# A change to a kernel

A Trainium2 kernel in raw Bass. Each change is traced through the code before it is run; then its result is given, and at the end why.

## The inputs

From the reference program:

~~~python
D_MODEL = 1024
BATCH = 1
SEQ = 256
DEPTH = 4
CHUNK = 64
N_MIXERS = 3
HEAD_DIM = 64
N_HEADS = D_MODEL // HEAD_DIM
D_FF = -(-8 * D_MODEL // (3 * 256)) * 256
RMS_EPS = 1e-6
ROPE_THETA = 10000.0
RW_DECAY_LORA = max(32, int(round(1.8 * D_MODEL ** 0.5 / 32)) * 32)
RW_AAA_LORA = max(32, int(round(1.8 * D_MODEL ** 0.5 / 32)) * 32)
RW_MV_LORA = max(32, int(round(1.3 * D_MODEL ** 0.5 / 32)) * 32)
RW_GATE_LORA = max(32, int(round(0.6 * D_MODEL ** 0.8 / 32)) * 32)
RW_GN_EPS = HEAD_DIM * 1e-5
SB_QBLOCK = 128
DS_TOPK_MAX = 256
DS_IDX_HEADS = 8
DS_IDX_DIM = 64
DS_QBLOCK = CHUNK
DS_IN_WIDTH = 3 * D_MODEL + DS_IDX_HEADS * DS_IDX_DIM + DS_IDX_DIM + DS_IDX_HEADS
N_RWKV = (DEPTH + 2) // 3
N_SB = (DEPTH + 1) // 3
N_DSA = DEPTH // 3
DEPTH_2 = 2
GRID_W = 64
CTX_LEN = 256
EPS = 1e-6
N_MOD = 9
D_FF_2 = 2816
CONV_A_W = 256
CONV_A_K = 3
SGU_W = 256
SGU_GROUPS = 4
SGU_GROUP_W = SGU_W // SGU_GROUPS
CHUNK_2 = 128
DA_HEADS = 4
DA_HEAD_DIM = 64
CONF_W = 256
def setup_inputs(seed=0):
    out = dict(first_inputs(seed))
    for name, value in second_inputs(seed + 1).items():
        if name != "x":
            out[name + "_2"] = value
    return out
def setup_inputs(seed=0):
    import zlib
    import numpy as np
    out = dict(_drawn_inputs(seed))
    spreads = {}
    factors = {'norm_mix': 3.098,
     'norm_ffn': 3.861,
     'rw_w1': 8.0,
     'rw_w2': 8.0,
     'rw_a0': 3.478,
     'rw_v0': 8.0,
     'rw_v1': 3.573,
     'rw_v2': 3.525,
     'rw_k_k': 5.325,
     'rw_k_a': 3.224,
     'rw_ln_w': 7.197,
     'rw_ln_b': 7.513,
     'ds_q_norm': 8.0,
     'ds_k_norm': 8.0,
     'norm_g_2': 4.588,
     'sgu_b_2': 56.1,
     'lam_p_2': 3.077,
     'subln_g_2': 200.0,
     'conf_db_2': 64.0,
     'conf_ln_g_2': 200.0,
     'conf_ln_b_2': 200.0,
     'final_g_2': 23.686}
    for name, (base, spread) in spreads.items():
        noise = np.random.default_rng([zlib.crc32(name.encode()), seed]).standard_normal(out[name].shape)
        drawn = base * np.exp(spread * noise) if base else spread * noise
        out[name] = jnp.asarray(drawn.astype(out[name].dtype))
    for name, factor in factors.items():
        out[name] = (out[name] * factor).astype(out[name].dtype)
    return out
~~~

## The kernel

This version passes the check below. Parts that the changes do not touch are left out, as marked.

~~~python
from contextlib import ExitStack, contextmanager
import numpy as np
import concourse.bass as bass
import concourse.mybir as mybir
F32 = mybir.dt.float32
F32R = mybir.dt.float32r
ACT = mybir.ActivationFunctionType
ALU = mybir.AluOpType
AX_X = mybir.AxisListType.X
P = 128
S = 256
TT = S // P
D = 1024
C = D // P
H = 16
DH = 64
# ... lines 17 to 19 left out
CHUNK = 64
NCH = S // CHUNK
L_W, L_A, L_G, L_V = 64, 64, 160, 32
# ... lines 23 to 30 left out
RING = 4
# ... lines 32 to 57 left out
    def after(self, eng, sem, n=1):
        have = self.at(eng, sem) + n
        self.start(eng, sem, have)
        if (sem, name_of(eng)) in self.turns:
            i, per = self.turns[sem, name_of(eng)]
            assert have > 0
            return i * per + have
        return have if have > 0 else None
# ... lines 66 to 93 left out
    return Projection(name, C, [(w, 0, 0, 1, 0, operand)], by_chunk=True)
def pair(name, w_a, col_a, kc_a, w_b, col_b, kc_b, n_out, operand_a, operand_b):
    return Projection(name, n_out // P, [(w_a, col_a, 0, kc_a, 0, operand_a), (w_b, col_b, 0, kc_b, 1, operand_b)])
def constants():
# ... lines 98 to 100 left out
    parts = {}
# ... lines 102 to 120 left out
    ang = (np.arange(S, dtype=np.float32)[None, :] * inv[np.arange(P) % half][:, None]).astype(np.float32)
    parts["cos_head"], parts["sin_head"] = np.cos(ang), np.sin(ang)
    inv = (np.float32(10000.0) ** (-np.arange(nf, dtype=np.float32) / np.float32(nf))).astype(np.float32)
    grid = np.stack([np.arange(S) // 64, np.arange(S) % 64]).astype(np.float32)
    d = np.arange(P) % DA_D
    ang = (grid[d // (2 * nf)] * inv[d % nf][:, None]).astype(np.float32)
    parts["cos_axial"], parts["sin_axial"] = np.cos(ang), np.sin(ang)
# ... lines 128 to 141 stand in the diff
        a = np.asarray(a, np.float32)
        at[name] = (n, a.shape[1])
        cols.append(a)
        n += a.shape[1]
    return np.ascontiguousarray(np.concatenate(cols, axis=1)), at
def vector_rows():
    rows, at, n = [], {}, 0
# ... lines 149 to 151 left out
        at[name] = n
# ... lines 153 to 156 left out
    rows, at, n = [], {}, 0
    for name, k in (("conv_a_w_2", CA_K * D2), ("conf_dw_2", CF_K * D2), ("conf_db_2", D2),
                    ("conf_ln_g_2", D2), ("conf_ln_b_2", D2)):
        at[name] = n
# ... lines 161 to 163 left out
def build(nc, a, out, CONST_AT):
# ... lines 165 to 168 left out
    ADA_GROUPS = N_MOD * D // ADA_N
    ADA_FIRST = ADA_GROUPS - 4 * NCH
    ADA_SETS = 3
    with ExitStack() as ctx:
        place = [-(-nc.sbuf_base // 64) * 64]
        def sb(name, cols, dt=F32, at=None):
            off = place[0] if at is None else at
            t = nc.alloc_sbuf_tensor_at(name, [P, cols], dt, offset=off)
            if at is None:
                place[0] += -(-cols * 4 // 64) * 64
            return t
# ... lines 180 to 190 left out
        CTX = sb("CTX", C * S)
# ... lines 192 to 200 left out
        eps = sb("eps", 3)
        STD = sb("STD", S)
        RSTD = sb("RSTD", S)
        silu = [sb(f"silu{i}", S) for i in range(2)]
        hid = sb("hid", S)
# ... lines 206 to 212 stand in the diff
        HL = sb("HL", FC * S, F32R, at=w_at[0] + FC * S * 4)
        OUTH = sb("OUTH", C * S, F32R, at=w_at[7])
        OUTL = sb("OUTL", C * S, F32R, at=w_at[8])
        SQSUM, SQLAST = (sb(f"sq{k}", S, at=w_at[5] + (C // 2 + k) * S * 4) for k in range(2))
        VF = sb("VF", C * S)
        l_at = place[0]
# ... lines 219 to 224 left out
        bank = [ctx.enter_context(nc.psum_tensor(f"bank{i}", [P, 512], F32)) for i in range(8)]
        def const(name):
            o, n = CONST_AT[name]
            return cst[:, o:o + n]
# ... lines 229 to 234 left out
        after, repeat = counts.after, counts.repeat
# ... lines 236 to 277 left out
        dve_step = sem("dve_step")
# ... lines 279 to 295 left out
        scan_in = sem("scan_in")
        gram_ready = sem("gram_ready")
        turned_ready = sem("turned_ready")
        turned_taken = sem("turned_taken")
        gram_taken = sem("gram_taken")
# ... lines 301 to 307 left out
        sol_taken = sem("sol_taken")
        chunk_out = sem("chunk_out")
        state_ready = sem("state_ready")
        y_taken = sem("y_taken")
        side_done = sem("side_done")
# ... lines 313 to 444 left out
        def steps_of(eng, g, per, step, peel=False, last_straight=False):
            full = g.steps // g.body
            first = 1 if peel or any(counts.at(eng, x) < 0 for x in per) else 0
            last = full - (1 if last_straight else 0)
# ... lines 449 to 474 left out
        def sp_direct(sp, name):
# ... lines 476 to 478 left out
            before = sum(x.n_panels for x in order[:order.index(g)] if not x.direct)
            for rnd in range(ADA_GROUPS):
                if rnd == 1:
                    sp.wait_ge(panels_done, before)
# ... lines 483 to 492 left out
        def sp_panels(sp, name):
# ... lines 494 to 496 left out
            def step(s, j):
                for k in range(g.pps):
                    slot = (g.p0 + j * g.pps + k) % RING
                    if behind_direct and isinstance(s, int) and s * g.pps + k < RING:
                        last = int(order[at - 1].name[3:]) * ADA_GROUPS * RING + RING * (ADA_GROUPS - ADA_SETS)
                        sp.wait_ge(direct_used, last + s * g.pps + k + 1)
# ... lines 503 to 518 left out
        def act_round(act, g, q):
            slot, n = (g.p0 + q) % RING, g.panels[q % g.pps][3] * g.width
            act.wait_ge(raw_landed[slot], after(act, raw_landed[slot], 16))
            act.activation(whi[slot][:, 0:n], raw[slot][:, 0:n], ACT.Copy).then_inc(hi_ready, 1)
        def act_panels(act, name, work=None, by_hand=False, then=None):
# ... lines 524 to 561 left out
        def act_prepare(act, host, s):
# ... lines 563 to 575 left out
            if (host, s) in ROOT_AT:
                act.wait_ge(sums_ready, after(act, sums_ready))
                act.activation(STD[:, :], bank[4][:, 0:S], ACT.Sqrt, bias=eps[:, 0:1], scale=1.0 / D).then_inc(std_ready, 1)
# ... lines 579 to 620 left out
        def act_high_parts(act, name, until):
            f = FFN[name]
            for c in range(high_made[0], until):
# ... lines 624 to 635 left out
                act.activation(AH_v[:, c, 0:S], xc, ACT.Copy, scale=f.gain(c)).then_inc(hi_part, 1)
# ... lines 637 to 757 left out
        def take_copy(dve, dst, scale=None):
            def take(s, j, banks):
                o = dst[:, bass.ds(s * S, S)]
                if scale is None:
                    dve.tensor_copy(o, banks[0][:, 0:S]).then_inc(bank_free, 1)
                else:
                    dve.tensor_scalar(o, banks[0][:, 0:S], scale, None, ALU.mult).then_inc(bank_free, 1)
            return take
        def take_tokens(dve, dst):
            def take(s, j, banks):
                for tt in range(TT):
                    dve.tensor_copy(dst[:, tt, bass.ds(s * S, S)], banks[tt][:, 0:S]).then_inc(bank_free, 1)
            return take
        def take_residual(dve, x, gate=None):
            def take(s, j, banks):
                o = x[:, bass.ds(s * S, S)]
                if gate is None:
                    dve.tensor_tensor(o, o, banks[0][:, 0:S], ALU.add).then_inc(bank_free, 1)
# ... lines 776 to 787 left out
        def act_norm(act, x, h=None, shift=None):
# ... lines 789 to 791 left out
            act.activation(STD[:, :], bank[4][:, 0:S], ACT.Sqrt, bias=eps[:, 0:1], scale=1.0 / D).then_inc(std_ready, 1)
            if h is None:
                return
            for c in range(C):
# ... lines 796 to 799 left out
                else:
                    act.activation(o, i, ACT.Copy).then_inc(hi_part, 1)
# ... lines 802 to 848 left out
        def act_ffn(act, name):
# ... lines 850 to 864 left out
            def gate(s, j, k):
                if k == 0 and isinstance(s, int) and s == 0:
                    act.wait_ge(sums_ready, after(act, sums_ready))
                    act.activation(STD[:, :], bank[4][:, 0:S], ACT.Sqrt, bias=eps[:, 0:1], scale=1.0 / D).then_inc(std_ready, 1)
# ... lines 869 to 888 left out
        def dve_ffn_explicit(dve, name):
            hidden = bank[5][:, 0:S]
            def take(s, j, banks):
                dve.wait_ge(silu_ready, after(dve, silu_ready))
                o = bass.ds(s * S, S)
                dve.tensor_tensor(hidden, silu[j % 2][:, :], banks[1][:, 0:S], ALU.mult).then_inc(bank_free, 2)
# ... lines 895 to 901 left out
        def dve_ffn(dve, name):
# ... lines 903 to 914 left out
            def step(s, j):
                banks = [bank[(g.t0 + j * g.tiles + t) % RING] for t in range(g.tiles)]
# ... lines 917 to 920 left out
                dve.tensor_tensor(bank[6][:, b * S:(b + 1) * S], banks[0][:, 0:S], RSTD[:, :], ALU.mult).then_inc(gate_ready, 1)
# ... lines 922 to 924 left out
                dve.tensor_tensor(up, banks[1][:, 0:S], RSTD[:, :], ALU.mult).then_inc(bank_free, 2)
# ... lines 926 to 954 left out
        def act_inverse_root(act, t):
            act.activation(t, t, ACT.Ln).then_inc(act_step, 1)
            act.wait_ge(act_step, after(act, act_step))
            act.activation(t, t, ACT.Exp, scale=-0.5).then_inc(root_ready, 1)
        offset = sb("offset", 4)
        log_probe = sb("log_probe", 1)
# ... lines 961 to 977 stand in the diff
        ADA_VISITS = (0, 3, 6, 9, 12, 15, 18, 20)
        CENTRE = sb("CENTRE", P, at=a_at)
        CENTRED, SPREAD = bank[0:4], bank[4:8]
        FIRST_TILES = 3
        cond = sb("cond", C * 32)
# ... lines 983 to 986 left out
        def lora_parts(layer):
            parts = [("w", RW_XB, lw1, L_W), ("a", RW_XB, la1, L_A)]
# ... lines 989 to 1024 left out
        def pe_lora_out(pe, part, act_known=False):
            name = part[0]
            banks = lora_banks(name)
# ... lines 1028 to 1059 left out
        def act_lora_out(act, part, j):
            name = part[0]
            dst = {"w": RW_CUM, "a": RW_A, "v": RW_XA, "g": RW_G}[name]
            banks = lora_banks(name)
# ... lines 1064 to 1078 left out
        def act_entry(act, layer):
            if layer:
# ... lines 1081 to 1083 left out
                act.activation(STD[:, :], bank[4][:, 0:S], ACT.Sqrt, bias=eps[:, 0:1], scale=1.0 / D).then_inc(std_ready, 1)
            tile = act_panels(act, f"rw{layer}.r", by_hand=True)
            def high(c):
                act.wait_ge(mixed_ready, after(act, mixed_ready))
                act.activation(AH_v[:, c, 0:S], rw_mixed(c), ACT.Copy).then_inc(hi_part, 1)
            for c in range(C):
# ... lines 1090 to 1092 left out
                act.activation(RW_H[:, c * S:(c + 1) * S], rw_h(c), ACT.Copy).then_inc(h_copied, 1)
# ... lines 1094 to 1153 left out
        def dve_take_r(dve, layer):
            dve.wait_ge(panels_done, after(dve, panels_done, C))
            for b in range(RING):
                dve.tensor_copy(RW_R[:, b * 2 * S:(b + 1) * 2 * S], bank[b][:, :]).then_inc(bank_free, 2)
            dve.wait_ge(bank_free, tiles_of(f"rw{layer}.r"))
        def act_rwkv(act, layer):
            j = layer // 3
            parts = lora_parts(layer)
# ... lines 1162 to 1170 left out
            act.wait_ge(lora_in, after(act, lora_in, len(parts)))
            for c in range(C):
                cs, scale = slice(c * S, (c + 1) * S), vec("rw_k_k", j, c)
# ... lines 1174 to 1180 left out
            act.wait_ge(lora_taken, after(act, lora_taken, 8 * len(parts)) - 8)
# ... lines 1182 to 1190 left out
            act.activation(RW_XB[:, :], RW_CUM[:, :], ACT.Exp, scale=DECAY).then_inc(exp_ready, 1)
            act.wait_ge(exp_ready, after(act, exp_ready))
            act.activation(RW_CUM[:, :], RW_CUM[:, :], ACT.Exp, scale=-DECAY).then_inc(exp_ready, 1)
            act.wait_ge(exp_ready, after(act, exp_ready))
            for s in range(4, C):
                tile(s)
            act_ada_rows(act, bank[0], ADA_FIRST)
# ... lines 1198 to 1209 stand in the diff
                        o, i = IT[:, h], banks[0][:, h]
# ... lines 1211 to 1216 stand in the diff
                        for c in (2 * lv - 2, 2 * lv - 1):
                            cs = slice(c * S, (c + 1) * S)
                            op = act.activation(RW_G[:, cs], RW_G[:, cs], ACT.Copy, scale=vec("rw_ln_w", layer // 3, c))
                        if lv == 4:
                            op.then_inc(gate_scaled, 1)
# ... lines 1222 to 1228 stand in the diff
                                   OUT_BANKS[k][:, h].rearrange("p (c t) -> p c t", t=CHUNK),
                                   ACT.Copy).then_inc(y_taken if ch < NCH - 1 else head_in, 1)
                act_ada_place(act, layer // 3, ADA_BANK, ADA_FIRST + 4 * ch, 4)
            out_panels = G[f"rw{layer}.out"]
            pairs = [slice(2 * p * S, 2 * (p + 1) * S) for p in range(4)]
            def squared_pair(p):
                act.wait_ge(centred, after(act, centred))
                act.activation(RW_B[:, pairs[p]], CENTRED[p][:, :], ACT.Square).then_inc(centre_squares, 1)
# ... lines 1237 to 1246 left out
            for p in range(4):
                act.wait_ge(spread_ready, after(act, spread_ready))
                act.activation(SPREAD[p][:, :], SPREAD[p][:, :], ACT.Ln, bias=eps[:, 2:3], scale=1.0 / DH).then_inc(act_step, 1)
            for p in range(4):
                act.wait_ge(act_step, after(act, act_step))
                act.activation(SPREAD[p][:, :], SPREAD[p][:, :], ACT.Exp, scale=-0.5).then_inc(root_ready, 1)
            for p in range(4):
                act.wait_ge(y_gated, after(act, y_gated))
                act.activation(OUTH[:, pairs[p]], SPREAD[p][:, :], ACT.Copy).then_inc(hi_part, 1)
# ... lines 1256 to 1275 left out
        def act_ada_rows(act, ps, groups):
            act.wait_ge(direct_used, after(act, direct_used, RING * groups))
            act.activation(ada_tok[0:32 * groups, :], ps[0:32 * groups, :], ACT.Copy).then_inc(ada_rows, 1)
# ... lines 1279 to 1295 left out
        def pe_scan(pe, layer):
            V = rw_values(layer)
            halves = [[(c, slice(DH * hh, DH * hh + DH)) for c in range(C // 2 * h, C // 2 * (h + 1)) for hh in range(2)]
                      for h in range(2)]
            heads = halves[0] + halves[1]
            visits = [0]
            SIDES = (slice(0, DH), slice(DH, 2 * DH))
            def other(r):
                return SIDES[1 - r.start // DH]
            def fill():
                ch, v = visits[0] // VISITS, visits[0] % VISITS
# ... lines 1307 to 1314 left out
            pe.wait_ge(scan_in, after(pe, scan_in))
            pe.wait_ge(ada_ready, after(pe, ada_ready))
            for ch in range(NCH):
                def tok(t, c, r):
                    return t[r, c * S + ch * CHUNK:c * S + (ch + 1) * CHUNK]
                def sq(t, c, r):
                    return t[r, c * DH:(c + 1) * DH]
                last = ch == NCH - 1
                def straight(o, stat, mov, c):
                    for r in SIDES:
                        mm = pe.matmul(sq(o, c, r), stat(c, r), mov(c, r), start=True, stop=True)
                    return mm
                def crossed(o, stat, mov, c):
                    for r, x in zip(SIDES, SIDES[::-1]):
                        mm = pe.matmul(sq(o, c, x), stat(c, r), mov(c, r), start=True, stop=True)
                    return mm
                def of(t):
# ... lines 1332 to 1355 stand in the diff
                    mm.then_inc(side_done, 1)
# ... lines 1357 to 1381 stand in the diff
                                o, y = blocks(o, lv, 1), blocks(y, lv, 1)
                            mm = pe.matmul(o, sq(LOFF, c, r), y, start=True, stop=True)
# ... lines 1384 to 1391 stand in the diff
                                           start=True, stop=True)
                            if lv < 5:
# ... lines 1394 to 1399 stand in the diff
                    pe.wait_ge(inv_taken, after(pe, inv_taken))
                    for c, r in halves[h]:
# ... lines 1402 to 1432 stand in the diff
        def pe_rwkv(pe, layer):
            parts = lora_parts(layer)
            pe_entry(pe, layer)
            if layer == 0:
                pe_small_tables(pe)
            pe.wait_ge(lora_landed, after(pe, lora_landed, 16 * (9 if layer else 7)))
            pe_lora(pe, parts[0], first=True)
# ... lines 1440 to 1485 left out
        def dve_scan(dve, layer):
            def masked(dst, src, mask):
                return dve.tensor_tensor(dst.rearrange("p (c t) -> p c t", t=DH), src.rearrange("p (c t) -> p c t", t=DH),
                                         const(mask).unsqueeze(1).to_broadcast([P, dst.shape[1] // DH, DH]), ALU.mult)
            def eye_minus(t):
                v = t.rearrange("p (c t) -> p c t", t=DH)
                return dve.scalar_tensor_tensor(v, v, -1.0, const("eye64").unsqueeze(1).to_broadcast([P, C, DH]),
                                                ALU.mult, ALU.add)
            wend = WEND[:, :].rearrange("p (c n) -> p c n", n=NCH)
            for ch in range(NCH):
# ... lines 1496 to 1515 stand in the diff
                        y, dy = blocks(IY[:, h], lv, 1), blocks(banks[1][:, h], lv, 1)
                        last = dve.tensor_tensor(y, y, dy, ALU.subtract)
                        if lv < 5:
                            x, dx = blocks(IX[:, h], lv, 0), blocks(banks[2][:, h], lv, 0)
                            dve.tensor_tensor(x, x, dx, ALU.subtract)
                            last = masked(LOFF[:, h], L_[:, h], f"lower{lv + 1}")
                        last.then_inc(inv_taken, 1)
# ... lines 1523 to 1536 left out
                for k, h in enumerate(HALF):
# ... lines 1538 to 1542 left out
                    if ch:
                        dve.tensor_tensor(STATE[:, h], STATE[:, h], src, ALU.add).then_inc(dve_step, 1)
                        dve.wait_ge(dve_step, after(dve, dve_step))
                        src = STATE[:, h]
                    dve.tensor_tensor(STATE[:, h].rearrange("p (c t) -> p c t", t=DH), src.rearrange("p (c t) -> p c t", t=DH),
                                      wend[:, cs, ch:ch + 1].to_broadcast([P, C // 2, DH]), ALU.mult).then_inc(state_ready, 1)
                    dve.wait_ge(state_ready, after(dve, state_ready))
            dve.wait_ge(head_in, after(dve, head_in, 2))
        def dve_rwkv(dve, layer):
# ... lines 1552 to 1560 left out
            mixed(3, RW_XB).then_inc(lora_in, 1)
# ... lines 1562 to 1569 left out
            mixed(4, RW_XB).then_inc(lora_in, 1)
# ... lines 1571 to 1583 left out
            mixed(5, RW_XB).then_inc(lora_in, 1)
# ... lines 1585 to 1605 left out
            dve.tensor_tensor(RW_K[:, :], t[:, :], RW_K[:, :], ALU.mult).then_inc(dve_step, 1)
# ... lines 1607 to 1625 left out
            tile(7)
            dve.wait_ge(bank_free, tiles_of(f"rw{layer}.v"))
            dve_heads(dve, lambda s, ps: dve.tensor_tensor(RW_BONUS[:, s], ps, V[:, s], ALU.mult)).then_inc(bonus_ready, 1)
            dve.wait_ge(lora_mid, after(dve, lora_mid, len(lora_parts(layer)) - 2))
            dve.wait_ge(exp_ready, after(dve, exp_ready))
            dve.wait_ge(exp_ready, after(dve, exp_ready))
# ... lines 1632 to 1640 stand in the diff
            pairs = [slice(2 * p * S, 2 * (p + 1) * S) for p in range(4)]
            dve.wait_ge(gate_scaled, after(dve, gate_scaled))
            for p in range(4):
                dve.wait_ge(centre_squares, after(dve, centre_squares))
                dve.tensor_tensor(yc[:, pairs[p]], CENTRED[p][:, :], RW_G[:, pairs[p]], ALU.mult).then_inc(centred_taken, 1)
            dve.wait_ge(centred_taken, after(dve, centred_taken, 4))
# ... lines 1647 to 1649 left out
            for p in range(4):
# ... lines 1651 to 1653 left out
                dve.tensor_tensor(SPREAD[p][:, :], SPREAD[p][:, :], RW_BONUS[:, pairs[p]], ALU.add).then_inc(y_gated, 1)
# ... lines 1655 to 1735 left out
        def act_sb(act):
# ... lines 1737 to 1740 left out
            def softplus(pair_):
# ... lines 1742 to 1744 left out
                for hd in pair_:
                    act.wait_ge(act_step, after(act, act_step))
                    act.activation(SB_SP[hd % 4], SB_SP[hd % 4], ACT.Exp, scale=-1.0).then_inc(act_step, 1)
# ... lines 1748 to 1764 left out
        def dve_sb(dve, layer):
# ... lines 1766 to 1768 left out
            def masked(hd):
                b = hd % 4
                dve.wait_ge(exps_ready, after(dve, exps_ready))
                ps = bank[SB_BANK[b]][:, 0:SB_N]
                dve.scalar_tensor_tensor(SB_SP[b], ps, 0.0, SB_SP[b], ALU.max, ALU.add).then_inc(dve_step, 1)
                dve.wait_ge(dve_step, after(dve, dve_step))
                dve.tensor_tensor(SB_MASKED[b], SB_SP[b], const("earlier"), ALU.mult).then_inc(later_in, 1)
                dve.tensor_tensor(SB_LOG[hd % 8], ps, SB_SP[b], ALU.subtract).then_inc(dve_step, 1)
                dve.wait_ge(dve_step, after(dve, dve_step))
                dve.wait_ge(later_in, after(dve, later_in))
# ... lines 1779 to 1782 left out
            def weights(hd):
                dve.wait_ge(att_raw, after(dve, att_raw))
                o = SB_LOG[hd % 8]
                dve.tensor_tensor(o, o, const("earlier"), ALU.mult).then_inc(att_ready, 1)
# ... lines 1787 to 1831 left out
        def sp_ds_small(sp):
            w = a["ds_w_in"][0]
            for k in range(2):
                sp.dma_start(
                    kiw[:, :].rearrange("p (c m) -> p c m", m=P)[:, :, k * DH:(k + 1) * DH],
                    w[:, DS_COLS:DS_COLS + DH].rearrange("(c p) m -> p c m", p=P)).then_inc(small_landed, 16)
            sp.dma_start(wiw[:, :].rearrange("p (c m) -> p c m", m=IDX_H),
                                         w[:, DS_COLS + DH:DS_COLS + DH + IDX_H].rearrange("(c p) m -> p c m", p=P)).then_inc(small_landed, 16)
        def pe_ds(pe):
# ... lines 1841 to 1852 left out
            def index(hd):
                r, c = head_rows(hd)
                if hd >= 4:
                    pe.wait_ge(idx_taken, after(pe, idx_taken))
                for qt in range(TT):
                    mm = pe.matmul(bank[4 + hd % 4][:, qt * S:(qt + 1) * S],
                                   DS_QI[r, c * S + qt * P:c * S + (qt + 1) * P], DS_QI[r, 4 * S:5 * S],
                                   start=True, stop=True)
                mm.then_inc(idx_ready, 1)
# ... lines 1862 to 1905 left out
            def turn(hd):
# ... lines 1907 to 1931 left out
        def act_ds(act):
# ... lines 1933 to 1940 left out
            def inverse_norms():
                for k in range(4):
                    act.wait_ge(ds_sums, after(act, ds_sums))
                    act.activation(bank[4 + k][:, :], bank[4 + k][:, :], ACT.Ln, bias=eps[:, 0:1],
                                   scale=1.0 / DH).then_inc(act_step, 1)
                for k in range(4):
                    act.wait_ge(act_step, after(act, act_step))
                    act.activation(bank[4 + k][:, :], bank[4 + k][:, :], ACT.Exp, scale=-0.5).then_inc(ds_roots, 1)
            def index(hd):
                act.wait_ge(idx_ready, after(act, idx_ready))
                o = bank[4 + hd % 4][:, :]
                act.activation(o, o, ACT.Relu).then_inc(idx_act, 1)
# ... lines 1953 to 1979 left out
            def turned(hd):
# ... lines 1981 to 1983 left out
                act.activation(DS_PT[hd % 2], bank[6 + hd % 2][:, :], ACT.Copy).then_inc(att_turned_taken, 1)
# ... lines 1985 to 1990 left out
        def dve_ds(dve, layer):
# ... lines 1992 to 2014 left out
            def index(hd):
                dve.wait_ge(idx_act, after(dve, idx_act))
                for qt in range(TT):
                    o = SC[:, qt * S:(qt + 1) * S]
                    op = dve.scalar_tensor_tensor(o, bank[4 + hd % 4][:, qt * S:(qt + 1) * S],
                                                  WI[:, qt * IDX_H + hd:qt * IDX_H + hd + 1], o, ALU.mult, ALU.add)
                op.then_inc(idx_taken, 1)
                dve.wait_ge(idx_taken, after(dve, idx_taken))
# ... lines 2023 to 2055 left out
            dve.tensor_scalar(WI[:, :], bank[5][:, 0:TT * IDX_H], IDX_H ** -0.5 * DH ** -0.5, None, ALU.mult).then_inc(dve_step, 1)
# ... lines 2057 to 2085 left out
            def logits(hd):
# ... lines 2087 to 2091 left out
                dve.scalar_tensor_tensor(l, bank[4 + hd % 2][:, :], DH ** -0.5, SEL, ALU.mult, ALU.add).then_inc(dve_step, 1)
# ... lines 2093 to 2158 left out
        def sp_setup(sp):
            sp.dma_start(cst[:, 0:IDENT], a["const"][:, 0:IDENT]).then_inc(const_landed, 16)
# ... lines 2161 to 2173 left out
        def sp_const_rest(sp):
            sp.dma_start(cst[:, IDENT:], a["const"][:, IDENT:]).then_inc(const_rest_landed, 16)
# ... lines 2176 to 2195 left out
        def pe_small_tables(pe):
# ... lines 2197 to 2199 left out
            pe.transpose(bank[5][:, 2 * NV2:2 * NV2 + 12], ROWS3[0:12, :], const("ident")[0:12, 0:12]).then_inc(vec_turned, 1)
# ... lines 2201 to 2230 left out
        def act_setup(act):
# ... lines 2232 to 2238 left out
            act.activation(X_SUMS, X_SUMS, ACT.Sqrt, bias=eps[:, 0:1], scale=1.0 / D).then_inc(std_ready, 1)
# ... lines 2240 to 2271 left out
        def pe_lambda(pe):
            pe.wait_ge(lam_in, after(pe, lam_in))
            pe.matmul(bank[6][:, 0:2], const("headones"), LAM[:, 2:4], start=True, stop=True).then_inc(lam_sums, 1)
# ... lines 2275 to 2284 left out
        def dve_modulation(dve, l):
            dve.wait_ge(ada_ready, (1 + NCH) * (l + 1))
# ... lines 2287 to 2341 left out
        def pe_ffn_turning(pe, name, turn=None):
# ... lines 2343 to 2358 left out
        def dve_ffn_turning(dve, name, l, turn=None):
# ... lines 2360 to 2388 left out
        def sp_gated_unit(sp, l):
# ... lines 2390 to 2392 left out
            for g in range(SG_G):
                sp.dma_start(SGB[DH * (g % 2):DH * (g % 2) + DH, (g // 2) * P:(g // 2 + 1) * P],
                                           a["sgu_b_2"][l, g].partition_broadcast(DH)).then_inc(sgu_landed, 16)
# ... lines 2396 to 2427 left out
        def pe_diff(pe, s):
            parts = keys_of(s)
# ... lines 2430 to 2440 left out
            def turn(u):
# ... lines 2442 to 2516 left out
        def pe_mix(pe, l, s):
# ... lines 2518 to 2557 left out
            scores, turn, output = pe_diff(pe, s)
            score_at, _, turn_at, output_at, last = unit_steps(s)
# ... lines 2560 to 2586 left out
        def act_mix(act, l, s):
# ... lines 2588 to 2631 left out
            score_at, _, turn_at, output_at, last = unit_steps(s)
# ... lines 2633 to 2669 left out
        def dve_mix(dve, l, s):
# ... lines 2671 to 2836 left out
            score_at, mix_at, _, output_at, last = unit_steps(s)
# ... lines 2838 to 3014 left out
    table, at = constants()
# ... lines 3016 to 3023 left out
~~~

## The check

Each version is built for the chip and then run in the instruction-level simulator with its race detector on. The run must end, and the outputs must be finite and agree with the reference within bounds. A version can fail by a data race, a semaphore race, a deadlock, NaN or inf, wrong values, a read of memory that it has not written, or a refusal by the build. The simulator fills memory that was never written with NaN and refuses most reads of bytes that still belong to an earlier tile. The race detector takes semaphore waits and drains, with what follows from them, as order. Queue order serves between TensorE's matmuls and transposes, except in the row-tile case below; on another engine it does not order a compute instruction's write after an earlier compute instruction's read, whatever the distance. It also counts as data races, when nothing orders them, two engines on one PSUM bank and 32-partition quadrant, reads included; two matmuls from different row tiles of one tiling mode into one bank and quadrant; and two Pool instructions in which different Q7 cores both read or both write the same 16 partitions, the cores being counted from each operand's start partition. A wait on an engine's compute instruction covers its earlier compute instructions. Most reads of SBUF or PSUM bytes last written under another tensor's name are refused, padding included.

## Change 1, to the kernel above

~~~diff
--- before.py
+++ after.py
@@ -128,14 +128,13 @@
     parts["earlier"] = np.concatenate([(st * P + p) < t[:, st * P:] for st in range(TT)], axis=1)
     parts["after"] = p > f
     j, i = np.arange(P)[:, None] % CHUNK, np.arange(CHUNK)[None, :]
-    parts["before"] = j < i
-    parts["upto"] = j <= i
     parts["below"] = j > i
     for lv in range(6):
         b = 2 ** lv
         parts[f"upper{lv}"] = ((j // b) % 2 == 0) & (i // b == j // b + 1)
         parts[f"lower{lv}"] = ((i // b) % 2 == 0) & (j // b == i // b + 1)
     parts["eye64"] = j == i
+    parts["past"] = np.concatenate([j < i, j <= i], axis=1)
     parts["carry"] = np.broadcast_to(t % CHUNK != 0, (P, S))
     at, cols, n = {}, [], 0
     for name, a in parts.items():
@@ -206,7 +205,11 @@
         place[0] += (64 - place[0]) % 256
         w_at = []
         W = []
-        for i in range(9):
+        front = sb("front", 4 * C * S)
+        for i in range(4):
+            w_at.append(place[0] - (4 - i) * C * S * 4)
+            W.append(front[:, i * C * S:(i + 1) * C * S])
+        for i in range(4, 9):
             w_at.append(place[0])
             W.append(sb(f"W{i}", C * S))
         HH = sb("HH", FC * S, F32R, at=w_at[0])
@@ -961,17 +964,21 @@
         LAM = sb("LAM", 8)
         RW_H, RW_D, RW_XA, RW_XB, RW_R, RW_K, RW_A, RW_CUM, RW_G = W[0], W[1], W[2], CTX, W[3], W[4], W[6], W[7], W[8]
         RW_T, KEPT = W[8], LAM
-        RW_Q, RW_P, RW_B, RW_C, RW_Y, RW_BONUS = W[3], W[0], W[1], W[4], W[6], W[2]
+        RW_Q, RW_P, RW_B, RW_Y, RW_BONUS = W[3], W[0], W[1], W[4], W[2]
         lora_wa, lora_g, lora_gv = silu[0], silu[1], hid
         WEND = sb("WEND", C * NCH)
         Q4 = 512
-        GBQ, GCP, GCQ = (CTX[:, k * Q4:(k + 1) * Q4] for k in range(3))
-        L_, VT, BT, CT = (W[7][:, k * Q4:(k + 1) * Q4] for k in range(4))
+        GPQ = [CTX[:, k * 2 * Q4:(k + 1) * 2 * Q4].rearrange("p (c k t) -> p c k t", k=2, t=DH) for k in range(2)]
+        PQ = front[:, :].rearrange("p (w n) -> p w n", w=4)[:, 0:4:3, :]
+        BC = sb("BC", 2 * C * S, at=w_at[6])[:, :].rearrange("p (c n s t) -> p c n s t", n=NCH, s=2, t=CHUNK)
         work = [sb(f"scan{k}", Q4, at=l_at + k * Q4 * 4) for k in range(7)]
-        IY, IX, IT, LOFF, RHS, SOL, STATE = (t[:, :] for t in work)
+        IY, IX, IT, LOFF, RHS, TBC1, STATE = (t[:, :] for t in work)
+        L_, VS, TBC = W[1][:, 0:Q4], [W[1][:, k * Q4:(k + 1) * Q4] for k in (1, 2)], [W[1][:, 3 * Q4:4 * Q4], TBC1]
+        PAST = const("past")
         KK_MIN = 1e-24
         HALF = [slice(h * Q4 // 2, (h + 1) * Q4 // 2) for h in range(2)]
-        INV_BANKS = [(bank[0], bank[1], bank[2]), (bank[3], bank[4], bank[6])]
+        INV_BANKS = [(bank[0], bank[3], bank[2]), (bank[1], bank[6], bank[4])]
+        GRAM_BANKS = [(bank[3], bank[2]), (bank[6], bank[4])]
         OUT_BANKS, STATE_BANKS = (bank[5], bank[4]), (bank[2], bank[6])
         ADA_BANK = bank[7]
         VISITS = 1 + 5 * 4 + 4
@@ -1198,12 +1205,13 @@
             act_lora_out(act, parts[-1], j)
             act_ada_place(act, layer // 3, bank[0], 0, ADA_FIRST)
             for ch in range(NCH):
-                for t, b in ((VT, 1), (BT, 1), (CT, 0)):
-                    if ch < NCH - 1 or t is VT:
-                        act.wait_ge(turned_ready, after(act, turned_ready))
-                        act.activation(t, bank[b][:, :], ACT.Copy).then_inc(turned_taken, 1)
-                act.wait_ge(rhs_ready, after(act, rhs_ready))
-                act.activation(RHS, bank[5][:, :], ACT.Copy).then_inc(rhs_taken, 1)
+                act.wait_ge(turned_ready, after(act, turned_ready))
+                act.activation(VS[0][DH:P, :], bank[1][DH:P, :], ACT.Copy)
+                act.activation(VS[1][0:DH, :], bank[1][0:DH, :], ACT.Copy).then_inc(turned_taken, 1)
+                if ch < NCH - 1:
+                    act.wait_ge(turned_ready, after(act, turned_ready))
+                    act.activation(TBC[0], bank[1][:, :], ACT.Copy)
+                    act.activation(TBC[1], bank[0][:, :], ACT.Copy).then_inc(turned_taken, 1)
                 for lv in range(1, 6):
                     for h, banks in zip(HALF, INV_BANKS):
                         act.wait_ge(inv_half, after(act, inv_half))
@@ -1211,6 +1219,9 @@
                         if lv == 5:
                             o, i = blocks(o, lv, 1), blocks(i, lv, 1)
                         act.activation(o, i, ACT.Copy).then_inc(inv_half_taken, 1)
+                    if lv == 2:
+                        act.wait_ge(rhs_ready, after(act, rhs_ready))
+                        act.activation(RHS, bank[5][:, :], ACT.Copy).then_inc(rhs_taken, 1)
                     if ch == 1 and lv < 5:
                         if lv == 1:
                             act.wait_ge(bonus_gated, after(act, bonus_gated))
@@ -1222,7 +1233,8 @@
                 act_ada_rows(act, ADA_BANK, 4)
                 for h, banks in zip(HALF, INV_BANKS):
                     act.wait_ge(sol_ready, after(act, sol_ready))
-                    act.activation(SOL[:, h], banks[0][:, h], ACT.Copy, scale=-1.0).then_inc(sol_taken, 1)
+                    for s, r in enumerate((slice(0, DH), slice(DH, P))):
+                        act.activation(VS[s][r, h], banks[0][r, h], ACT.Copy, scale=-1.0).then_inc(sol_taken, 1)
                 for k, h in enumerate(HALF):
                     act.wait_ge(chunk_out, after(act, chunk_out))
                     act.activation(v3(RW_Y)[:, k * C // 2:(k + 1) * C // 2, ch * CHUNK:(ch + 1) * CHUNK],
@@ -1332,24 +1344,24 @@
                     return lambda c, r: tok(t, c, r)
                 def eye(c, r):
                     return const("ident")[r, r]
+                def keys(c, r):
+                    return BC[r, c, ch].rearrange("p s t -> p (s t)")
+                def queries(c, r):
+                    return PQ[r, :, c * S + ch * CHUNK:c * S + (ch + 1) * CHUNK]
                 for c in range(C):
-                    mm = straight(bank[0], of(RW_P), of(RW_B), c)
+                    mm = straight(bank[0], of(RW_P), lambda c, r: BC[r, c, ch, SIDES.index(r), :], c)
                     turn = crossed(bank[1], of(V), eye, c)
                 mm.then_inc(gram_ready, 1)
                 turn.then_inc(turned_ready, 1)
-                if ch:
-                    pe.wait_ge(state_ready, after(pe, state_ready))
-                for c in range(C):
-                    straight(bank[3], of(RW_B), of(RW_P), c)
-                    mm = crossed(bank[2], of(RW_C), of(RW_P), c)
-                mm.then_inc(gram_ready, 1)
-                if ch:
-                    pe.wait_ge(state_ready, after(pe, state_ready))
-                    pe.wait_ge(y_taken, after(pe, y_taken, 2))
-                for c in range(C):
-                    straight(bank[6], of(RW_B), of(RW_Q), c)
-                    mm = crossed(bank[4], of(RW_C), of(RW_Q), c)
-                mm.then_inc(gram_ready, 1)
+                for h in range(2):
+                    if ch:
+                        pe.wait_ge(state_ready, after(pe, state_ready))
+                    if ch and h:
+                        pe.wait_ge(y_taken, after(pe, y_taken, 2))
+                    for c, r in halves[h]:
+                        mm = pe.matmul(GRAM_BANKS[h][SIDES.index(r)][:, c % 4 * P:(c % 4 + 1) * P], keys(c, r), queries(c, r),
+                                       start=True, stop=True)
+                    mm.then_inc(gram_ready, 1)
                 if ch:
                     for c, r in heads:
                         mm = pe.matmul(sq(bank[5], c, r), tok(RW_P, c, r), sq(STATE, c, r), start=c == 0, stop=False)
@@ -1357,25 +1369,16 @@
                 pe.wait_ge(turned_taken, after(pe, turned_taken))
                 pe.wait_ge(gram_taken, after(pe, gram_taken))
                 if not last:
-                    for c in range(C):
-                        mm = straight(bank[1], of(RW_B), eye, c)
-                        turn = crossed(bank[0], of(RW_C), eye, c)
+                    for c, r in heads:
+                        mm = pe.matmul(bank[1 - SIDES.index(r)][:, c * DH:(c + 1) * DH], keys(c, r), eye(c, r), start=True, stop=True)
                     mm.then_inc(turned_ready, 1)
-                    turn.then_inc(turned_ready, 1)
                 fill()
-                pe.wait_ge(gram_taken, after(pe, gram_taken, 2))
-                if ch:
-                    pe.wait_ge(side_done, after(pe, side_done))
-                for c, r in heads:
-                    x = other(r)
-                    mm = pe.matmul(sq(bank[5], c, r), sq(GCP, c, x), sq(VT, c, x), start=not ch and c == 0, stop=c == C - 1)
-                mm.then_inc(rhs_ready, 1)
                 for lv in range(1, 6):
                     for h in range(2):
                         fill()
                         pe.wait_ge(inv_taken, after(pe, inv_taken))
                         if lv == 1 and h == 0 and not last:
-                            pe.wait_ge(turned_taken, after(pe, turned_taken, 2))
+                            pe.wait_ge(turned_taken, after(pe, turned_taken))
                         for c, r in halves[h]:
                             o, y = sq(INV_BANKS[h][0], c, r), sq(IY, c, r)
                             if lv == 5:
@@ -1384,8 +1387,8 @@
                         mm.then_inc(inv_half, 1)
                     for h in range(2):
                         fill()
-                        if lv == 1 and h == 1:
-                            pe.wait_ge(gram_taken, after(pe, gram_taken))
+                        if lv == 1:
+                            pe.wait_ge(gram_taken, after(pe, gram_taken, 2))
                         pe.wait_ge(inv_half_taken, after(pe, inv_half_taken))
                         for c, r in halves[h]:
                             mm = pe.matmul(blocks(sq(INV_BANKS[h][1], c, r), lv, 1), sq(IX, c, r), blocks(sq(IT, c, r), lv, 1),
@@ -1394,6 +1397,13 @@
                                 mm = pe.matmul(blocks(sq(INV_BANKS[h][2], c, r), lv, 0), sq(IT, c, r), blocks(sq(IX, c, r), lv, 0),
                                                start=True, stop=True)
                         mm.then_inc(inv_off, 1)
+                    if lv == 2:
+                        if ch:
+                            pe.wait_ge(side_done, after(pe, side_done))
+                        for c, r in heads:
+                            x, s = other(r), SIDES.index(r)
+                            mm = pe.matmul(sq(bank[5], c, r), GPQ[s][x, c, 0, :], sq(VS[s], c, x), start=not ch and c == 0, stop=c == C - 1)
+                        mm.then_inc(rhs_ready, 1)
                 pe.wait_ge(rhs_taken, after(pe, rhs_taken))
                 for h in range(2):
                     fill()
@@ -1402,31 +1412,25 @@
                         mm = pe.matmul(sq(INV_BANKS[h][0], c, r), sq(IY, c, r), sq(RHS, c, r), start=True, stop=True)
                     mm.then_inc(sol_ready, 1)
                 firsts, lasts = (0, C // 2), (C // 2 - 1, C - 1)
-                for h in range(2):
-                    for c in range(C // 2 * h, C // 2 * (h + 1)):
-                        if not last:
-                            for r in SIDES:
-                                x = other(r)
-                                mm = pe.matmul(sq(STATE_BANKS[h], c, r), sq(CT, c, x), sq(VT, c, x), start=c in firsts, stop=False)
-                        if ch:
-                            for r in SIDES:
-                                mm = pe.matmul(sq(OUT_BANKS[h], c, r), sq(STATE, c, r), tok(RW_Q, c, r), start=c in firsts, stop=False)
-                    mm.then_inc(side_done, 1)
-                for h in range(2):
-                    pe.wait_ge(side_done, after(pe, side_done))
-                    for c, r in halves[h]:
-                        x = other(r)
-                        mm = pe.matmul(sq(OUT_BANKS[h], c, r), sq(VT, c, x), sq(GCQ, c, x), start=not ch and c in firsts, stop=False)
-                    mm.then_inc(side_done, 1)
+                if ch:
+                    for h in range(2):
+                        for c, r in halves[h]:
+                            mm = pe.matmul(sq(OUT_BANKS[h], c, r), sq(STATE, c, r), tok(RW_Q, c, r), start=c in firsts, stop=False)
+                        mm.then_inc(side_done, 1)
                 for h in range(2):
                     fill()
-                    pe.wait_ge(side_done, after(pe, side_done))
-                    pe.wait_ge(sol_taken, after(pe, sol_taken))
+                    if ch:
+                        pe.wait_ge(side_done, after(pe, side_done))
+                    pe.wait_ge(sol_taken, after(pe, sol_taken, 2))
                     for c, r in halves[h]:
-                        mm = pe.matmul(sq(OUT_BANKS[h], c, r), sq(SOL, c, r), sq(GBQ, c, r), start=False, stop=c in lasts)
+                        s = SIDES.index(r)
+                        mm = pe.matmul(sq(OUT_BANKS[h], c, r), VS[s][:, c * DH:(c + 1) * DH], GPQ[s][:, c, 1, :],
+                                       start=not ch and c in firsts, stop=c in lasts)
                     if not last:
                         for c, r in halves[h]:
-                            mm = pe.matmul(sq(STATE_BANKS[h], c, r), sq(BT, c, r), sq(SOL, c, r), start=False, stop=c in lasts)
+                            s = SIDES.index(r)
+                            mm = pe.matmul(sq(STATE_BANKS[h], c, r), TBC[s][:, c * DH:(c + 1) * DH], VS[s][:, c * DH:(c + 1) * DH],
+                                           start=True, stop=True)
                     mm.then_inc(chunk_out, 1)
             assert visits[0] == NCH * VISITS
             pe.wait_ge(ada_ready, after(pe, ada_ready))
@@ -1496,20 +1500,26 @@
                 dve.wait_ge(gram_ready, after(dve, gram_ready))
                 masked(L_, bank[0][:, :], "below")
                 masked(IX, bank[0][:, :], "lower0").then_inc(gram_taken, 1)
-                dve.wait_ge(gram_ready, after(dve, gram_ready))
-                masked(IY, bank[3][:, :], "upper0").then_inc(dve_step, 1)
                 dve.wait_ge(gram_taken, after(dve, gram_taken))
                 eye_minus(IX)
+                for h in range(2):
+                    dve.wait_ge(gram_ready, after(dve, gram_ready))
+                    for s, r in enumerate((slice(0, DH), slice(DH, P))):
+                        g = GRAM_BANKS[h][s][r, :].rearrange("p (c k t) -> p c k t", k=2, t=DH)[:, :, 0, :]
+                        y = IY[r, HALF[h]].rearrange("p (c t) -> p c t", t=DH)
+                        op = dve.tensor_tensor(y, g, const("upper0")[r, :].unsqueeze(1).to_broadcast([DH, C // 2, DH]), ALU.mult)
+                op.then_inc(dve_step, 1)
                 dve.wait_ge(dve_step, after(dve, dve_step))
                 eye_minus(IY)
                 for h in HALF:
                     masked(LOFF[:, h], L_[:, h], "lower1").then_inc(inv_taken, 1)
-                masked(GCP, bank[2][:, :], "before").then_inc(gram_taken, 2)
-                dve.wait_ge(gram_ready, after(dve, gram_ready))
-                masked(GBQ, bank[6][:, :], "upto")
-                masked(GCQ, bank[4][:, :], "upto").then_inc(gram_taken, 1)
+                for h in range(2):
+                    for s in range(2):
+                        g = GRAM_BANKS[h][s][:, :].rearrange("p (c t) -> p c t", t=P)
+                        o = GPQ[s][:, h * C // 2:(h + 1) * C // 2].rearrange("p c k t -> p c (k t)")
+                        dve.tensor_tensor(o, g, PAST.unsqueeze(1).to_broadcast([P, C // 2, P]), ALU.mult).then_inc(gram_taken, 1)
                 dve.wait_ge(inv_taken, after(dve, inv_taken, 2))
-                dve.wait_ge(gram_taken, after(dve, gram_taken, 3))
+                dve.wait_ge(gram_taken, after(dve, gram_taken, 4))
                 for lv in range(1, 6):
                     for h, banks in zip(HALF, INV_BANKS):
                         dve.wait_ge(inv_off, after(dve, inv_off))
@@ -1632,9 +1642,13 @@
             g64 = [x[:, :].rearrange("p (g t) -> p g t", t=CHUNK) for x in (kk, RW_CUM)]
             dve.tensor_tensor(g64[0][:, :, 1:CHUNK], g64[0][:, :, 1:CHUNK], g64[1][:, :, 0:CHUNK - 1], ALU.mult)
             dve.tensor_copy(WEND[:, :].unsqueeze(2), g64[1][:, :, CHUNK - 1:CHUNK])
-            dve.tensor_tensor(RW_Q[:, :], RW_R[:, :], RW_CUM[:, :], ALU.mult)
-            dve.tensor_tensor(RW_C[:, :], RW_K[:, :], RW_XB[:, :], ALU.mult)
-            dve.tensor_tensor(b[:, :], b[:, :], RW_XB[:, :], ALU.mult).then_inc(scan_in, 1)
+            dve.tensor_tensor(RW_Q[:, :], RW_R[:, :], RW_CUM[:, :], ALU.mult).then_inc(dve_step, 1)
+            dve.wait_ge(dve_step, after(dve, dve_step))
+            for s, r in enumerate((slice(0, DH), slice(DH, P))):
+                for side, t in ((s, b), (1 - s, RW_K)):
+                    grown, t = (x[r, :].rearrange("p (c n t) -> p c n t", n=NCH, t=CHUNK) for x in (RW_XB, t))
+                    op = dve.tensor_tensor(BC[r, :, :, side, :], t, grown, ALU.mult)
+            op.then_inc(scan_in, 1)
             dve.wait_ge(scan_in, after(dve, scan_in))
             dve_scan(dve, layer)
             yc = RW_P
~~~

### Trace

**1. Hunks in order.**
- Constants: `before`, `upto` go; `past` [128,128] comes after `eye64`.
- W[0..3] become column slices of one tensor `front`.
- RW_C goes; RW_Y moves W[6]→W[4]. GPQ[0..1] fill CTX; PQ views `front`; BC lies over W6+W7; L_, VS[0], VS[1], TBC[0] lie in W[1]; TBC[1] replaces SOL; INV_BANKS and GRAM_BANKS are re-dealt.
- ACT: VS copies, TBC copies, RHS copy moved to lv 2, SOL split by side.
- PE: fused grams, fused turns, moved RHS, fused output and state matmuls.
- DVE: IY per side, GPQ masks, BC build before `scan_in`.

**2. Layout.** `front` takes 4·C·S columns, and `w_at[i] = place[0] - (4 - i)*C*S*4` gives the old addresses. `0:4:3` picks w=0 and 3, which are RW_P=W[0] and RW_Q=W[3]. BC has 8·4·2·64 = 4096 columns = 2·C·S, exactly W6 and W7, ending where OUTL's W8 begins. Each GPQ is 1024 columns, so two fill CTX. W[1] holds 4·512. The constants' total width is unchanged: 64+64 out, 128 in.

**3. Does the BC build overwrite something still being read?** BC covers RW_CUM (W[7]), read by the `g64` product, WEND and RW_Q. RW_Q now carries `then_inc(dve_step, 1)` and is waited on, which covers the earlier DVE reads too. ACT's last printed write of RW_CUM is behind two `exp_ready` waits. RW_A (W[6]) has its DVE uses earlier in the same queue; other uses are in left-out lines. `grown, t = (... for x in (RW_XB, t))` evaluates its tuple at once, so the rebinding of `t` is harmless. All four (half, side) pairs are written: r=0:64 sides 0,1; r=64:128 sides 1,0. Reads come after `scan_in`, under the name BC.

**4. Do the row halves meet?** For s=0, side 0 (gram rows 0:64) is b and rows 64:128 are k. VS[0] gets V in DH:P (crossed sends r=0:64 there) and −SOL in 0:64. For s=1, side 1 is b, so rows 64:128 are b, with −SOL there and V in 0:64. The K=128 product is therefore k·V − b·SOL for both sides, which the old pair of matmuls accumulated. `PAST` masks P with j<i and Q with j≤i, as before. TBC[s] = keysᵀ has the same row order: `bank[1 - s]` puts s=0 in bank 1, copied to TBC[0]. This agrees.

**5. Row tiles in one bank and quadrant?** Gram matmuls have K=64 and write all 128 partitions. Side 0 goes to bank 3 or 6, side 1 to bank 2 or 4, never shared. Turns: side 0 to bank 1, side 1 to bank 0. Before them, bank 0 was written straight and bank 1 crossed; the waits on `gram_taken` and `turned_taken` stand between. RHS: at ch≥1 the state part runs r→r in bank 5, then the V part x→r; between them stands `pe.wait_ge(side_done, after(pe, side_done))`, now at lv 2. The output sum again has a `side_done` wait between STATE·Q and the K=128 matmul. The next chunk's crossed write of bank 1 follows SOL's straight one, behind `sol_taken`. No pair is left open.

**6. Counts per chunk.**
- `gram_ready`: PE 1+1+1; DVE waits 1+1+1.
- `gram_taken`: DVE 1+4=5, waits 1 then 4; PE waits 1, then 2 for each h at lv 1.
- `turned_ready`/`turned_taken`: 2 when not last, else 1, on both sides.
- `sol_taken`: ACT 4, PE 2+2.
- `side_done`: ch=0 none raised, none waited on; ch≥1 raises 1+2, waits 1+1+1.
- `y_taken`: 2 in h=1 only. `state_ready`: 1+1.
- fill: 1+20+2+2 = 25 = VISITS.

**7. Can the moved RHS deadlock?** At lv 2 ACT copies both IT halves, then waits on `rhs_ready`. PE's lv 2 off-diagonals need those two copies, then it sends RHS; before lv 3 it needs only DVE's `inv_taken`. DVE waits on `inv_off`, already sent. For ch=1, `bonus_gated` at lv 1 keeps its place. Nothing cycles.

**8. PSUM reuse, ch=0, 1, 3.** At lv 1, h=0 writes banks 3 and 2 after gram counts 2 and 3, which are GPQ's two h=0 reads; the IY reads lie earlier on DVE. h=1 writes 6 and 4 after counts 4 and 5. Banks 0 and 1 are overwritten by `inv_half` after the second `turned_taken`, whose increment follows both TBC copies; in ch=3 the gram and VS waits cover them. The state result goes to banks 2 and 6: bank 6 is now the subtractor for IY at lv 5, and PE's h=1 wait on `inv_taken` before SOL covers that read. In ch≥1 the h=0 gram reuses banks 3 and 2 after the first `state_ready`, by which DVE has read state bank 2; h=1 reuses 6 and 4 after the second and both `y_taken`. Bank 5's state part comes after those too.

**9. Accumulation flags.** The PSUM page says `first_mm` clears a bank's bits on the written quadrants. State matmuls now all have `start=True, stop=True`, one per column block, so nothing accumulates and data stay. Output in ch=0 starts at c=0 (bank 5) and c=4 (bank 4), once per r; later blocks find clear bits and overwrite. In ch≥1 the start is on STATE·Q and the new matmul adds. RHS starts at c=0 in either case. Values hold.

**10. SBUF reuse.** VS and L_ overwrite b, read by DVE before `scan_in`; ACT writes only after PE's `turned_ready`. In the next chunk that same wait covers PE's reads of VS and TBC. GPQ overwrites RW_XB after DVE's wait on `scan_in`, later behind `gram_ready`. RW_Y overwrites RW_K in W[4] only after `chunk_out`. OUTH over BC's half comes after the scan. Reading W6 under its own name before a fresh write would be refused; later users of W[6] are left out.

**11. DVE order and legality.** IX is written, waited on by `gram_taken`, then changed in place. IY's last op raises `dve_step`, covering four writes before `eye_minus(IY)`. Each IY op has one PSUM input, and its SBUF operands start at the same r, as do BC's inputs, so the Vector page's quadrant hang does not arise. BC's output patterns have c and n mergeable. The moving operand `queries` is [64,2,64], 128 elements, into a flat [128,128] output; both have 128 free elements, and only the builder's shape check is unprinted.

**12. Weighing.** No fault is found. The riskiest moved access is the x→r RHS matmul into bank 5 over the other row tile's state part, behind the `side_done` wait at lv 2. Next is BC over RW_CUM, closed by the new `dve_step` wait. What remains is builder acceptance of the stepped PQ view and left-out users of W[4] and W[6]. The forecast is a pass.

Verdict before the run: it passes the check (chance of passing: 82 in 100).

### Result

The version passed the check. It also gave the right result on a Trainium2 chip.

## Why change 1 passed

A near version failed with a data race:

~~~text
RaceCondition: Single-core race (core 0)
WRITE(BC_114) without proper synchronization with prior op READ(W7_91) which is DVE instruction #149, but this WRITE is only synchronized with DVE instructions through #142.
Prior Instruction I-34154 : DVE TensorTensor out=[dt.float32@W3_87_set:[[2048, 128], [1, 2048]]] in=[dt.float32@W3_87_set:[[2048, 128], [1, 2048]], dt.float32@W7_91_set:[[2048, 128], [1, 2048]]] op=AluOpType.mult 
Current Instruction I-34155 : DVE TensorTensor out=[dt.float32@BC_114_set:[[4096, 64], [128, 32], [1, 64]]] in=[dt.float32@W1_85_set:[[2048, 64], [1, 2048]], dt.float32@CTX_70_set:[[2048, 64], [1, 2048]]] op=AluOpType.mult 
~~~

From that version to this one (the hunks that bear on the fault; 7 others are left out):

~~~diff
--- before.py
+++ after.py
@@ -1638,5 +1643,6 @@
             dve.tensor_tensor(g64[0][:, :, 1:CHUNK], g64[0][:, :, 1:CHUNK], g64[1][:, :, 0:CHUNK - 1], ALU.mult)
             dve.tensor_copy(WEND[:, :].unsqueeze(2), g64[1][:, :, CHUNK - 1:CHUNK])
-            dve.tensor_tensor(RW_Q[:, :], RW_R[:, :], RW_CUM[:, :], ALU.mult)
+            dve.tensor_tensor(RW_Q[:, :], RW_R[:, :], RW_CUM[:, :], ALU.mult).then_inc(dve_step, 1)
+            dve.wait_ge(dve_step, after(dve, dve_step))
             for s, r in enumerate((slice(0, DH), slice(DH, P))):
                 for side, t in ((s, b), (1 - s, RW_K)):
~~~

The easiest place to break is the build of `BC`. It sits at `at=w_at[6]` with 4096 columns, so its upper half covers W[7], which is `RW_CUM`. The product into `RW_Q` reads `RW_CUM` just before the first `BC` write, both on the DVE. The check's text gives the deciding rule: on an engine other than TensorE, queue order does not order a compute instruction's write after an earlier compute instruction's read, whatever the distance.

The near version lacked `.then_inc(dve_step, 1)` on that product and the `dve.wait_ge(dve_step, after(dve, dve_step))` after it. Its message names exactly this pair: I-34154 reads W7_91 into W3_87, and I-34155 writes BC_114 from W1_85 and CTX_70. That is the first trip, s=0 with `b` and `RW_XB`. The write was synchronized only through DVE #142, while the reader was #149.

In this version the wait covers the product and, since a wait on an engine's compute instruction covers its earlier compute instructions, also the `g64` product and the `WEND` copy that read `RW_CUM`. The run passed, and the chip run of this version was right. Whether the near version would go wrong on a chip was not run; the skill's Vector page says a next op does not normally start until the pipe empties, but calls that no data-visibility fence.

The trace in hindsight. Step 3 decided it: it named the new `dve_step` wait as what separates the three `RW_CUM` reads from the `BC` writes, the pair in the near version's message. Step 12 ranked the bank 5 row-tile order first and this place second; no run shows the bank 5 wait removed. The recounts hold: 5 `gram_taken` per chunk against waits of 1 and 4, 4 `sol_taken` against 2+2, 25 fills. The result settles the open doubts of step 11 (the builder's shape check for `queries`) and step 12 (the stepped `PQ` view, left-out users of W[4] and W[6]). Steps 3, 10 and 12 leaned on left-out lines for W[6], and said so.

To carry over. When a new tensor is laid over a buffer that the same Vector queue has just read, look for a semaphore wait between the last read and the first write, since this check gives queue order no credit there.
